# A change to a kernel

A Trainium2 kernel in Tile. Each change is traced through the code before it is run; then its result is given, and at the end why.

## The inputs

From the reference program:

~~~python
D_MODEL = 1024
BATCH = 1
SEQ = 1024
DEPTH = 1
RET_HEADS = 4
RET_DK = 256
RET_DV = 512
RET_CHUNK = 128
RET_QK_W = RET_HEADS * RET_DK
RET_V_W = RET_HEADS * RET_DV
ATT_GROUPS = ((128, 1), (512, 4), (2048, 16))
N_ATT_GROUPS = len(ATT_GROUPS)
ATT_HEADS_PER_GROUP = 4
ATT_HEAD_DIM = 128
ATT_GROUP_W = ATT_HEADS_PER_GROUP * ATT_HEAD_DIM
N_ATT_HEADS = N_ATT_GROUPS * ATT_HEADS_PER_GROUP
REL_BUCKETS = 32
REL_MAX_DIST = 2048
D_FF = 4 * D_MODEL
N_BRANCHES = 2
RMS_EPS = 1e-6
GN_EPS = 1e-5
ROPE_BASE = 10000.0
IN_SIZES = ([RET_QK_W, RET_QK_W, RET_V_W, RET_V_W]
            + [ATT_GROUP_W] * (3 * N_ATT_GROUPS)
            + [D_MODEL] * N_BRANCHES)
IN_COLS = sum(IN_SIZES)
IN_OFFSETS = [sum(IN_SIZES[:i + 1]) for i in range(len(IN_SIZES) - 1)]
kernel_name = "hybrid_retention_dilated_attn_block"
_drawn_inputs = setup_inputs
def setup_inputs(seed: int = 0) -> dict:
    key = jax.random.key(seed)
    ks = jax.random.split(key, 18)
    nrm = jax.random.normal
    f32 = jnp.float32
    return {
        "x": nrm(ks[0], (BATCH, SEQ, D_MODEL), f32),
        "c": nrm(ks[1], (BATCH, D_MODEL), f32),
        "w_ada": nrm(ks[2], (DEPTH, D_MODEL, 6 * D_MODEL), f32) * D_MODEL ** -0.5,
        "b_ada": nrm(ks[3], (DEPTH, 6 * D_MODEL), f32) * 0.02,
        "norm1_g": 1.0 + 0.02 * nrm(ks[4], (DEPTH, D_MODEL), f32),
        "w_in": nrm(ks[5], (DEPTH, D_MODEL, IN_COLS), f32) * D_MODEL ** -0.5,
        "rel_bias": nrm(ks[6], (REL_BUCKETS, N_ATT_HEADS), f32) * 0.5,
        "ret_gn_g": 1.0 + 0.02 * nrm(ks[7], (DEPTH, RET_V_W), f32),
        "ret_gn_b": 0.02 * nrm(ks[8], (DEPTH, RET_V_W), f32),
        "w_ret_out": nrm(ks[9], (DEPTH, RET_V_W, D_MODEL), f32) * RET_V_W ** -0.5,
        "w_att_out": nrm(ks[10], (DEPTH, ATT_GROUP_W, D_MODEL), f32) * ATT_GROUP_W ** -0.5,
        "w_o": nrm(ks[11], (DEPTH, D_MODEL, D_MODEL), f32) * D_MODEL ** -0.5,
        "norm2_g": 1.0 + 0.02 * nrm(ks[12], (DEPTH, D_MODEL), f32),
        "w_ff1": nrm(ks[13], (DEPTH, D_MODEL, D_FF), f32) * D_MODEL ** -0.5,
        "w_ff2": nrm(ks[14], (DEPTH, D_FF, D_MODEL), f32) * D_FF ** -0.5,
        "norm_f_g": 1.0 + 0.02 * nrm(ks[15], (D_MODEL,), f32),
    }
def setup_inputs(seed=0):
    import zlib
    import numpy as np
    out = dict(_drawn_inputs(seed))
    spreads = {}
    factors = {'norm1_g': 5.291,
     'ret_gn_g': 21.418,
     'ret_gn_b': 21.525,
     'norm2_g': 13.749,
     'norm_f_g': 21.063,
     'rel_bias': 14.762}
    for name, (base, spread) in spreads.items():
        noise = np.random.default_rng([zlib.crc32(name.encode()), seed]).standard_normal(out[name].shape)
        drawn = base * np.exp(spread * noise) if base else spread * noise
        out[name] = __import__('jax').numpy.asarray(drawn.astype(out[name].dtype))
    for name, factor in factors.items():
        out[name] = (out[name] * factor).astype(out[name].dtype)
    return out
~~~

## The kernel

This version passes the check below. Parts that the changes do not touch are left out, as marked.

~~~python
import itertools
import math
from contextlib import ExitStack
import numpy as np
import concourse.bass as bass
import concourse.tile as tile
from concourse import mybir
from concourse._compat import with_exitstack
F32 = mybir.dt.float32
F32R = mybir.dt.float32r
AF = mybir.ActivationFunctionType
ALU = mybir.AluOpType
AX = mybir.AxisListType
P = 128
D = 1024
S = 1024
NK = D // P
H = 4
C = 128
NC = S // C
DV = 512
DFF = 4096
NEG = -1e30
RMS_EPS = 1e-6
GN_EPS = 1e-5
QSCALE = 128 ** -0.5
GROUPS = ((128, 1), (512, 4), (2048, 16))
COVER = ((0, 1, 2, 3), (4, 5, 6), (9,))
GATES = tuple(i for i in range(16) if not any(i in c for c in COVER))
# ... lines 30 to 37 stand in the diff
VC_N1 = 0
VC_N2 = 8
VC_NF = 16
VC_BADA = 24
VC_GNG = 72
VC_GNB = 88
VC_W = 104
class Steps:
# ... lines 46 to 49 left out
    def mark(self):
        self.marks.append(sum(len(loads) for loads, _, _ in self.steps))
    def add(self, body, loads=(), manual=False):
        self.steps.append((list(loads), body, manual))
    def run(self, pre):
        nc = self.nc
        flat = [ld for loads, _, _ in self.steps for ld in loads]
        raws = {}
        state = {"issued": 0, "used": 0, "hold": len(flat)}
        def issue(hold=None):
            state["hold"] = hold or state["hold"]
            while state["issued"] < min(state["hold"], state["used"] + self.depth):
                i = state["issued"]
                raw = self.pool.tile([P, 1024], F32, tag="raw", name=f"raw{i}")
                src = flat[i][0]
# ... lines 65 to 67 left out
        results = [[] for _ in self.steps]
        def weights_of(s):
            return sum(getattr(p, "weight", False) for _, p in self.steps[s][0])
        def prepare(s, room, only=False):
# ... lines 72 to 74 left out
            while len(results[s]) < len(loads):
# ... lines 76 to 80 left out
                elif only:
# ... lines 82 to 84 left out
                results[s].append(prep(raws.pop(state["used"])))
                state["used"] += 1
                issue()
        pre(issue, lambda room: prepare(0, room), self.marks + [len(flat)])
        for s, (loads, body, manual) in enumerate(self.steps):
# ... lines 90 to 92 left out
            if manual:
                body(lambda room=3 - mine, only=False: prepare(s + 1, room, only), *args)
            else:
                room = 3 - max(mine, 1)
                for t in (s + 1, s + 2):
                    if t < len(self.steps) and self.steps[t][2] and not self.steps[t][0]:
                        break
                    if t < len(self.steps) and room > 0:
                        done = sum(getattr(p, "weight", False) for _, p in self.steps[t][0][:len(results[t])])
# ... lines 102 to 107 left out
def block_kernel(ctx, tc, io, stop=None, dbg=None):
    nc = tc.nc
    ctx.enter_context(tc.manual_schedule())
    def fv(t):
        return t.bitcast(F32)
    dram = ctx.enter_context(tc.tile_pool(name="dram", bufs=1, space=bass.MemoryType.DRAM))
    cst = ctx.enter_context(tc.tile_pool(name="cst", bufs=1))
# ... lines 115 to 126 left out
    def ps_mm(name):
        return PS["p"].tile([P, 2, 512], F32, tag="mm", bufs=2, name=name)
    def ps_s(name, shape=(P, 512)):
        return PS["p"].tile(list(shape), F32, tag="s", bufs=PS["n"], name=name)
    vec = cst.tile([P, VC_W], F32, name="vec")
    ct = cst.tile([P, CS_W], F32, name="ct")
    mods = cst.tile([P, 48], F32, name="mods")
# ... lines 134 to 140 stand in the diff
    gnv = gnt[:, :32], gnt[:, 32:]
    ident = ct[:, CS_ID:CS_ID + P]
    ones = ct[:, CS_ONE:CS_ONE + 1]
    mhalf = ct[:, CS_MH:CS_MH + 8]
    SH1, SC1, G1, SH2, SC2, G2 = (8 * i for i in range(6))
    steps = Steps(nc, wraw, 3)
    def split_w(raw):
        hi = whl.tile([P, 1024], F32R, tag="wh", name=raw.name + "h")
        lo = whl.tile([P, 1024], F32R, tag="wl", name=raw.name + "l")
        nc.scalar.copy(hi, raw)
# ... lines 151 to 153 left out
    def mm3(outs, w, xs, first, last, skip=False):
        wh, wl = w
        for o, (xh, xl) in zip(outs, xs):
            nc.tensor.matmul(o, wl, xh, start=first, stop=False, skip_group_check=skip)
        for o, (xh, xl) in zip(outs, xs):
            nc.tensor.matmul(o, wh, xl, start=False, stop=False, skip_group_check=skip)
        for o, (xh, xl) in zip(outs, xs):
            nc.tensor.matmul(o, wh, xh, start=False, stop=last, skip_group_check=skip)
# ... lines 162 to 166 left out
    class Blocks:
# ... lines 168 to 172 left out
        def prep(self, *items):
            for q, n in items:
# ... lines 175 to 186 left out
                kind = self.slots.pop(0)
                t = self.place(kind, f"{self.name}w{q}{n}")
                nc.scalar.copy(t[:, :512], src)
# ... lines 190 to 192 left out
        def flush(self):
            if self.low:
                _, _, t, src = self.low
                self.low = None
                nc.vector.tensor_sub(t[:, 512:], src, fv(t[:, :512]))
        def mm(self, q, n, ms=range(4)):
# ... lines 199 to 202 left out
            if ps[bank] is None:
                ps[bank] = ps_s(f"{self.name}p{q}{bank}")
            t, kind = self.w[q, n]
            for m in ms:
                mm3([ps[bank]], (t[:, m * P:m * P + P], t[:, 512 + m * P:512 + m * P + P]), [self.x[OPERAND[n], m]],
                    m == 0 and n not in ("12", "s4", "22"), m == 3, True)
            if ms[-1] == 3 and self.kept(kind):
                self.slots.append(kind)
        def post(self, q, n):
            a, d, b, c = self.ps[q]
            if n == "11":
                self.t[q] = self.temps(f"{self.name}t{q}")
                nc.scalar.copy(self.t[q][0], a)
# ... lines 216 to 221 left out
            elif n == "12":
                self.out(q, "11", a)
            elif n == "22":
                self.out(q, "21", c, u)
            elif n == "s4":
                self.out(q, "12", u, d)
        def run(self, items, sums, before=lambda q, n: None, after=lambda q, n: None, ahead=()):
            items_ahead = lambda i: i + 1 < len(items) and items[i + 1][1] in ahead
            for i, (q, n) in enumerate(items):
# ... lines 231 to 233 left out
                    self.post(q, n)
                while sums and len(self.slots) > 1:
                    self.prep(sums.pop(0))
                if not items_ahead(i):
                    self.flush()
                if n not in ahead:
                    self.post(q, n)
# ... lines 241 to 246 stand in the diff
    hl = [hpool.tile([P, S], F32R, name=f"hl{k}") for k in range(NK)]
    def halves(h, l):
        return [(h[:, :512], l[:, :512]), (h[:, 512:], l[:, 512:])]
    hx = [halves(hh[k], hl[k]) for k in range(NK)]
    decay = right0.tile([P, H * C], F32, name="decay")
    cs = right0.tile([P, 2, S], F32, name="cossin")
    x_ctx = ExitStack()
# ... lines 254 to 261 left out
    bias_d = [[dram.tile([P, 384], F32, name=f"biasd{g}_{a}") for a in range(4)] for g in range(3)]
    early = {}
    def early_load(k):
        for i in (SC1 + k, SH1 + k):
            early[i] = x4(f"em{i}")
            nc.sync.dma_start(early[i], io["w_ada"][i])
        nc.sync.dma_start(xt[k], io["xT"][k])
    def rstd_rows(acc, name, pool, meanwhile=None):
        nb = acc.shape[1] // P
        ss = ps_s(name + "ss")
        for b in range(nb):
# ... lines 273 to 275 left out
        return rstd_of(ss[:, :nb], name, pool)
    def rstd_of(ss, name, pool):
        nb = ss.shape[1]
        rs = pool.tile([P, 8], F32, tag="rs", bufs=2, name=name + "rs")
        nc.vector.tensor_scalar(rs[:, :nb], ss, 1.0 / D, RMS_EPS, op0=ALU.mult, op1=ALU.add)
        nc.gpsimd.tensor_tensor(rs[:, :nb], rs[:, :nb], mhalf[:, :nb], op=ALU.pow)
        return rs
    def rstd_bcast(rs, b0, nb, name):
        rb = ps_s(name + "rb")
        for b in range(nb):
            nc.tensor.matmul(rb[:, b * P:(b + 1) * P], rs[:, b0 + b:b0 + b + 1].to_broadcast([P, P]),
                             ident, start=True, stop=True)
        return rb[:, :nb * P]
# ... lines 289 to 295 left out
    def startup(issue, prepare, limits):
# ... lines 297 to 301 left out
        nc.sync.dma_start(crow, io["c"])
        xn = [x4(f"xn{b}") for b in range(NC)]
        for b in range(NC):
            nc.sync.dma_start(xn[b], io["x"][b])
            if b == 1:
                nc.sync.dma_start(rel[:32], io["rel_bias"])
                for g in range(3):
                    nc.sync.dma_start(bias_cut(onehot, g)[:33], io["onehot"][:, 384 * g:384 * g + 384])
# ... lines 310 to 351 left out
    def mod_prep(i):
        def prep(raw):
            nc.vector.scalar_tensor_tensor(raw, raw, 1.0, cb, op0=ALU.mult, op1=ALU.mult,
                                           accum_out=mods[:, i:i + 1])
            nc.vector.tensor_add(mods[:, i:i + 1], mods[:, i:i + 1], vec[:, VC_BADA + i:VC_BADA + i + 1])
        return prep
    def mod_load(i):
        return io["w_ada"][i], mod_prep(i)
    def h1_mods(k):
        sh = mods[:, SH1 + k:SH1 + k + 1]
# ... lines 362 to 382 left out
        for i, _ in enumerate(gen):
# ... lines 384 to 387 left out
        for _ in gen:
# ... lines 389 to 391 left out
        for i, _ in enumerate(main):
# ... lines 393 to 398 left out
    R = {}
    def open_ret():
        x_ctx.close()
        R["p"] = ret_ctx.enter_context(tc.tile_pool(name="ret", bufs=1, reuse_waits="tile"))
        R["state"] = R["p"].tile([P, 2, DV], F32, name="state")
        R["sh"] = R["p"].tile([P, 2, DV], F32R, name="stateh")
        R["sl"] = R["p"].tile([P, 2, DV], F32R, name="statel")
    def etile(name, dt=F32):
        return R["p"].tile([P, 1024], dt, tag="E", bufs=12, name=name)
# ... lines 408 to 432 left out
    def dma_sum(out, x, y):
        flat = lambda t: t.rearrange("p a b -> p (a b)").rearrange("p (a b) -> p a b", b=2048)
        nc.gpsimd.dma_start(flat(out), flat(x))
        nc.gpsimd.dma_start(flat(out), flat(y), accum_op=ALU.add, max_dma_last_dim=8192)
# ... lines 437 to 446 left out
    hd = {}
    NG = H * NC
    qk_d = [dram.tile([P, 4, S], F32, name=f"qkd{h}") for h in range(H)]
    v_d = [dram.tile([P, NC, 2, DV], F32, name=f"vd{h}") for h in range(H)]
    def fetch(i):
        h, c = divmod(i, NC)
        if i > 1:
            hd["qk", i] = R["p"].tile([P, 4, C], F32, tag="qk", bufs=4, name=f"qk{h}{c}")
# ... lines 455 to 465 left out
        hd["v", i] = v
        nc.sync.dma_start(fv(v), v_d[h][:, c])
    def flat(ps):
        return ps.rearrange("p a b -> p (a b)")
    def jit_qk(i):
        src = hd["qk", i]
        if i > 1:
            t = R["p"].tile([P, 2, 4, C], F32R, tag="j", bufs=2, name=f"j{i}")
# ... lines 474 to 476 left out
        nc.scalar.copy(t[:, 0], src)
        nc.gpsimd.tensor_sub(t[:, 1], src, fv(t[:, 0]))
        hd["j", i] = t
    def s_kt(i):
        p = R["p"]
        g = i
        h, c = divmod(g, NC)
        t = hd["j", g]
        ps = ps_s(f"sT{h}{c}")
        for i in range(2):
            nc.tensor.matmul(ps[:, :2 * C], t[:, 0, 2 + i, :], t[:, :, i, :], start=i == 0, stop=False,
                             skip_group_check=True)
            nc.tensor.matmul(ps[:, :C], t[:, 1, 2 + i, :], t[:, 0, i, :], start=False, stop=i == 1,
                             skip_group_check=True)
        pk = ps_s(f"kT{h}{c}", (P, 2, P)) if c < NC - 1 else None
        if pk is not None:
            for i in range(2):
                nc.tensor.transpose(pk[:, i, :], hd["qk", g][:, 2 + i], ident)
        sm = p.tile([P, C], F32, tag="sm", bufs=1, name=f"sm{h}{c}")
        smh = p.tile([P, C], F32R, tag="smh", bufs=2, name=f"smh{h}{c}")
        sml = p.tile([P, C], F32R, tag="sml", bufs=2, name=f"sml{h}{c}")
        nc.scalar.copy(sm, ps[:, :C])
        nc.vector.tensor_add(sm, sm, ps[:, C:2 * C])
        nc.vector.tensor_mul(sm, sm, decay[:, h * C:(h + 1) * C])
        nc.scalar.copy(smh, sm)
        nc.vector.tensor_sub(sml, sm, fv(smh))
        hd["s", g] = (smh, sml)
        if pk is not None:
            kd = ct[:, CS_KDEC + h:CS_KDEC + h + 1]
            kh = p.tile([P, 2, P], F32R, tag="kh", bufs=1, name=f"kh{h}{c}")
            kl = p.tile([P, 2, P], F32R, tag="kl", bufs=1, name=f"kl{h}{c}")
            nc.scalar.mul(kh, pk, kd)
            nc.vector.scalar_tensor_tensor(flat(kl), flat(pk), kd, fv(flat(kh)), op0=ALU.mult, op1=ALU.subtract)
            hd["k", g] = (kh, kl)
    def on_T(h, c):
        po = ps_s(f"oT{h}{c}", (P, 4, P))
        on = hd["o", h, c]
        if c == 0:
            hd["on", h] = [etile(f"on{h}{e}") for e in range(4)]
        for e in range(4):
            nc.tensor.transpose(po[:, e, :], on[:, e * P:(e + 1) * P], ident)
        for e in range(4):
            nc.scalar.copy(hd["on", h][e][:, c * C:(c + 1) * C], po[:, e, :])
    def u_final(h, es=range(4)):
        for e in es:
            i = h * 4 + e
            t = hd["on", h][e]
            for hf in range(2):
                neg = 16 if hf == i % 2 else 0
                b = t[:, 512 * hf:512 * hf + 512]
                nc.scalar.activation(b, b, AF.Identity, scale=gnv[0][:, neg + i:neg + i + 1],
# ... lines 528 to 533 stand in the diff
        if g + 3 < NG:
            fetch(g + 3)
        if c % 4 == 0:
            hd["rgw"] = w
            hd["rgp"] = ps_mm(f"rg{h}{c}")
        if c in (4, 5):
            hd["srg", h, c - 2] = etile(f"srg{h}{c - 2}")
            nc.sync.dma_start(hd["srg", h, c - 2], srg_d[h][c - 4])
        ks = range(2 * (c % 4), 2 * (c % 4) + 2)
        if g == 0:
# ... lines 544 to 564 stand in the diff
        po = ps_s(f"o{h}{c}")
        if c > 0:
            t = hd["j", g]
            for i in range(2):
# ... lines 569 to 577 stand in the diff
            on_T(*divmod(g - 1, NC))
        if g > 0:
            proj_mm(hd["rgp"], hd["rgw"], ks[1:])
        bn = p.tile([P, 6], F32, tag="bn", bufs=2, name=f"bn{h}{c}")
        ba = p.tile([P, 2], F32, tag="ba", bufs=2, name=f"ba{h}{c}")
# ... lines 583 to 594 stand in the diff
        if h > 0 and c < 4:
            u_final(h - 1, (c,))
    def wsplit(ap):
        return ap, split_w
    va_d = [dram.tile([S, 512], F32, name=f"vad{g}") for g in range(3)]
    aq_d = {(p, g, a): dram.tile([P, S], F32, name=f"aqd{p}{g}{a}") for p in range(2) for g in range(3) for a in range(2)}
    h12_d = [dram.tile([P, 2, 512], F32, name=f"h12d{m}") for m in range(4)]
    av = {}
    def av_k(g, k, w):
        ws = slice((k % 2) * 512, (k % 2) * 512 + 512)
        if k == 0:
            av[g] = [ps_s(f"av{g}{c}") for c in range(NC)]
# ... lines 607 to 612 left out
        for group in groups:
            for c in range(NC):
                for x, j in group:
                    nc.tensor.matmul(av[g][c], x[k][:, c * C:(c + 1) * C], w[j][:, ws], start=k == 0 and (x, j) == parts[0],
                                     stop=k == NK - 1 and (x, j) == parts[2], skip_group_check=True)
        for c in range(NC) if k == NK - 1 else ():
            if c % 2 == 0:
                t = x4(f"avo{g}{c}")
            o = t[:, DV * (c % 2):DV * (c % 2) + DV]
            nc.scalar.copy(o, av[g][c])
            nc.sync.dma_start(va_d[g][c * C:(c + 1) * C], o)
    def split_first(raw):
        hi = whl.tile([P, 1024], F32R, tag="wh", name=raw.name + "h")
        lo = whl.tile([P, 1024], F32R, tag="wl", name=raw.name + "l")
        nc.scalar.copy(hi, raw)
        first["lows"].append(lambda: nc.vector.tensor_sub(lo, raw, fv(hi)))
        return hi, lo
    split_first.weight = True
    def av_first(kk):
        def body(ahead, w):
            for k in (2 * kk, 2 * kk + 1):
                if k == 0:
                    for j, rb in enumerate(first["rb"]):
                        nc.scalar.copy(rb1[:, 512 * j:512 * j + 512], rb)
                if k % 2 == 0:
                    ahead(1)
                if k + 1 < NK:
                    h1_mods(k + 1)
                    h1_scale(k + 1)
                    if first["lows"]:
                        first["lows"].pop(0)()
# ... lines 644 to 646 left out
                    elif k + 2 < NK:
# ... lines 648 to 671 left out
    def sums_of_h(name):
        low = None
        for m in range(4):
# ... lines 675 to 677 left out
            sh = mods[:, SH1 + k:SH1 + k + 1]
# ... lines 679 to 699 left out
    def av_step(g, kk):
        def body(w):
            if (g, kk) == (1, 0):
# ... lines 703 to 705 left out
                sh = mods[:, SH1:SH1 + NK].rearrange("p (m j) -> p m j", j=2)
# ... lines 707 to 725 left out
    PAIRS = [{"r": r_pairs, "a": a_pairs, "g": g_pairs, "s": s_pairs}[i].pop(0) for i in "rsrarsrarsrarsraggagga"]
# ... lines 727 to 729 left out
        pair = PAIRS[q]
# ... lines 731 to 747 left out
        pair = PAIRS[q]
# ... lines 749 to 775 left out
    def rotate(q):
        _, t, h = PAIRS[q]
# ... lines 778 to 791 left out
    def queries_keys(ahead):
        sums_of_h("t4")
        for _ in range(4):
# ... lines 795 to 804 left out
        def after(q, n):
# ... lines 806 to 809 left out
            if n == ORDER[-1] and PAIRS[q][0] == "r":
                while turns:
                    drain(turns.pop())
# ... lines 813 to 819 left out
        while turns:
            drain(turns.pop())
        values(ahead)
    VPLAN = {"11": ("11", 1, "a"), "12": ("21", 1, "b"), "s1": ("t1", 1, "c"), "s2": ("t2", -1, "a"),
             "s3": ("t3", -1, "a"), "22": ("t4", -1, "a"), "s4": ("22", 1, "c")}
    VSEQ = [(hp, n) for hp in range(2) for n in VPLAN]
# ... lines 826 to 829 left out
    def v_load(i):
        hp, n = VSEQ[i]
# ... lines 832 to 834 left out
    def v_w(i, j):
        lo, hi, sign = V["w", i, j], v_place(i, "h", j), float(VPLAN[VSEQ[i][1]][1])
        nc.scalar.activation(hi, fv(lo), AF.Copy, scale=sign)
        V["w", i, j] = hi, lo
        V["low", i, j] = lo, hi, sign
    def v_low(i, j):
        lo, hi, sign = V.pop(("low", i, j))
        if sign > 0:
            nc.vector.tensor_sub(lo, fv(lo), fv(hi))
        else:
            nc.vector.scalar_tensor_tensor(lo, fv(lo), -1.0, fv(hi), op0=ALU.mult, op1=ALU.subtract)
    def v_mm(i, p):
        hp, n = VSEQ[i]
        x, _, bank = VPLAN[n]
        new = n in ("11", "12", "s1")
        if new:
            V["ps", bank, p] = ps_s(f"v{bank}{hp}{p}")
        for m in range(4):
            xh, xl = (t[:, p * P:p * P + P] for t in XA[x, m])
            wh, wl = (t[:, 512 * (m % 2):512 * (m % 2) + 512] for t in V["w", i, m // 2])
            mm3([V["ps", bank, p]], (xh, xl), [(wh, wl)], new and m == 0, m == 3, True)
    def v_post(i, p):
        hp, n = VSEQ[i]
# ... lines 858 to 861 left out
        if n in ("11", "s2"):
            nc.scalar.copy(r1, ps)
# ... lines 864 to 868 left out
        if n != "s4" and i > len(VSEQ) - 4:
            t = x4(f"vo{i}{p}", F32R).rearrange("p (a b) -> p a b", a=2)
        elif n != "s4":
            t = wraw.tile([P, 2, DV], F32R, tag="raw", name=f"vo{i}{p}")
        if n == "22":
            nc.scalar.mul(t[:, 0], ps, -1.0)
            nc.vector.scalar_tensor_tensor(t[:, 1], ps, -1.0, fv(t[:, 0]), op0=ALU.mult, op1=ALU.subtract)
        else:
            src, dst = {"12": (r1, r1), "s3": (r2, r2), "s4": (r1, r2)}[n]
            (nc.vector.tensor_sub if n == "s3" else nc.vector.tensor_add)(dst, src, ps)
            nc.scalar.copy(t[:, 0], dst)
# ... lines 880 to 885 stand in the diff
            v_low(0, j)
# ... lines 887 to 892 stand in the diff
                    v_post(*V["post"].pop())
                V["post"].append((i, p))
                if p < 2 and i < last:
                    v_w(i + 1, p)
                    if p:
# ... lines 898 to 903 stand in the diff
                    first["release"]()
                if i == last - 1 and p in (1, 2):
                    jit_qk(p - 1)
                if i == last - 1 and p == 3:
                    ahead(2)
                if i == last and p == 0:
# ... lines 910 to 912 left out
        v_post(*V["post"].pop())
# ... lines 914 to 916 left out
        s_kt(0)
        banks(False)
    for kk in range(4):
        steps.add(av_first(kk), [(io["w_av"][kk], split_first)], manual=True)
    for g in (1, 2):
        for kk in range(4):
# ... lines 923 to 935 stand in the diff
    def open_att():
        ret_ctx.close()
        r0.close()
        A["r1"] = right_ctx.enter_context(tc.tile_pool(name="right1", bufs=1, side="right", reuse_waits="tile"))
        A["p"] = att_ctx.enter_context(tc.tile_pool(name="att", bufs=1, reuse_waits="tile"))
    def ring(name, dt=F32R):
# ... lines 942 to 956 left out
    def by_blocks(ps, g):
        v = flat(ps)
# ... lines 959 to 974 left out
    def bias_load(pair):
        bt = A["p"].tile([P, 1280], F32, tag="bias", name=f"bias{pair}")
        A["bias"] = bt
# ... lines 978 to 988 left out
    def bias_of(g, a, full):
        bt = A["bias"]
# ... lines 991 to 994 left out
    def q_prep(pair, g, a):
        def prep(raw):
            hi, lo = ring(f"qh{pair}{g}{a}"), ring(f"ql{pair}{g}{a}")
            nc.scalar.mul(hi, raw, QSCALE)
            nc.vector.scalar_tensor_tensor(lo, raw, QSCALE, fv(hi), op0=ALU.mult, op1=ALU.subtract)
            A["q", g, a] = (hi, lo)
        return prep
# ... lines 1002 to 1007 left out
    def scores_gen(pair, g, a):
        p = A["p"]
        (qh, ql), (kh, kl) = A["q", g, a], A["k", g, a]
        t = p.tile([P, GW[g]], F32, tag=f"P{g}", bufs=2, name=f"P{pair}{g}{a}")
        A["P", g, a] = t
        for bank in SB[g]:
# ... lines 1014 to 1023 left out
            if all(x[1] == n for x in cols):
# ... lines 1025 to 1032 left out
                nb = len(bank)
# ... lines 1034 to 1039 left out
    def scores_end(pair, g, a):
        p, t, st = A["p"], A["P", g, a], A["st"]
        if g == 0:
            nc.vector.reduce_max(st[:, g, 0:1, a], t[:, 0:128], axis=AX.X)
            nc.vector.reduce_max(st[:, g, 1:8, a], t[:, 128:].rearrange("p (b x) -> p b x", b=7), axis=AX.X)
        elif g == 1:
            tv = t.rearrange("p (r x) -> p r x", r=4)
            sv = st[:, g].rearrange("p (r n) x -> p r n x", n=2)
            nc.vector.reduce_max(sv[:, :, 0, a], tv[:, :, 0:128], axis=AX.X)
            nc.vector.reduce_max(sv[:, :, 1, a], tv[:, :, 128:384], axis=AX.X)
        else:
            nc.vector.reduce_max(st[:, g, :, a], t.rearrange("p (b x) -> p b x", b=8), axis=AX.X)
        ng = p.tile([P, 8], F32, tag="ng", bufs=2, name=f"ng{pair}{g}{a}")
        nc.vector.tensor_scalar_mul(ng, st[:, g, :, a], -1.0)
        for blk in range(8):
            v = pslice(g, t, blk)[0]
            nc.scalar.activation(v, v, AF.Exp, bias=ng[:, blk:blk + 1], accum_out=st[:, g, blk, 2 + a:3 + a])
    def v_rows(pair, g, j):
# ... lines 1058 to 1060 left out
        elif g == 1:
# ... lines 1062 to 1069 left out
    def v_fetch(pair, g):
        for j in range(2):
            lo = A["l", g, j] = v_tile(pair, g, j, "vl")
            nc.sync.dma_start(fv(lo).rearrange("p (a b) -> p a b", a=4), v_rows(pair, g, j))
    def v_split(pair, g):
        for j in range(2):
            lo = A["l", g, j]
            hi = v_tile(pair, g, j, "vh")
            nc.scalar.copy(hi, fv(lo))
# ... lines 1079 to 1085 left out
    def natural(t, g, x):
        if g == 0:
            ap = [[x, P], [P * x, 8], [1, x]]
        elif g == 1:
# ... lines 1090 to 1095 left out
    def stats_out(pair, g):
        if g == 1:
            A["stn"] = A["p"].tile([P, 3, 8, 4], F32, tag="stn", name=f"stn{pair}")
        d = dram.tile([S, 4], F32, name=f"std{pair}{g}")
        nc.sync.dma_start(natural(d, g, 4), blocks(A["st"][:, g], g))
        nc.sync.dma_start(A["stn"][:, g], natural(d, 0, 4))
    def weights(pair):
        p, st = A["p"], A["st"]
# ... lines 1104 to 1109 stand in the diff
        for g in range(3):
# ... lines 1111 to 1120 stand in the diff
        A["w", 0] = wt[:, 0]
        ds = [dram.tile([S, 2], F32, name=f"wtd{pair}{g}") for g in (1, 2)]
        for g in (1, 2):
            nc.sync.dma_start(natural(ds[g - 1], 0, 2), wt[:, g])
        for g in (1, 2):
            nc.sync.dma_start(blocks(wg[:, g - 1], g), natural(ds[g - 1], g, 2))
            A["w", g] = wg[:, g - 1]
# ... lines 1128 to 1142 left out
    def pv_tr(pair, g, a, bank):
        p, t = A["p"], A["P", g, a]
        pt = ps_s(f"pt{pair}{g}{a}{bank[0]}")
        for i, (q, half, k) in enumerate(bank):
# ... lines 1147 to 1150 left out
        nc.scalar.copy(ph[:, :n], pt[:, :n])
        nc.vector.tensor_sub(pl[:, :n], pt[:, :n], fv(ph[:, :n]))
        return ph, pl
    def pv_mm(g, a, bank, pt, acc, seen):
        ph, pl = pt
        runs = []
        for i, (q, half, k) in enumerate(bank):
            if runs and runs[-1][2] == k and q == runs[-1][1] + runs[-1][3] and q % 4 != 0:
                runs[-1][3] += 1
            else:
                runs.append([i, q, k, 1])
        for i, q, k, n in runs:
            cs = slice(i * 128, (i + n) * 128)
# ... lines 1164 to 1168 left out
            nc.tensor.matmul(o, v[1], ph[:, cs], start=first, stop=False, skip_group_check=True)
            nc.tensor.matmul(o, v[0], pl[:, cs], start=False, stop=False, skip_group_check=True)
            nc.tensor.matmul(o, v[0], ph[:, cs], start=False, stop=True, skip_group_check=True)
    def pv_end(pair, g, a, acc):
        f = flat(acc)
        sumt = A["P", 0, a][:, :1024]
        if g == 0:
            nc.scalar.copy(sumt, f)
# ... lines 1177 to 1180 left out
        if g == 2:
# ... lines 1182 to 1184 left out
            nc.scalar.copy(ah, sumt)
            nc.vector.tensor_sub(al, sumt, fv(ah))
            A["att", h] = (ah, al)
    def pv(pair, *groups):
# ... lines 1189 to 1191 left out
        def mm(g, a, bank, pt):
            if (g, a) not in accs:
                accs[g, a] = (ps_mm(f"pv{pair}{g}{a}"), set())
# ... lines 1195 to 1199 left out
        for item in items:
            if item[2] is PT[item[0]][0]:
                del A["scaled", item[0], item[1]]
            queue.append((*item, pv_tr(pair, *item)))
            yield item is items[2]
            if len(queue) == 3:
                yield mm(*queue.pop(0))
# ... lines 1207 to 1219 left out
    combos = [(g, a) for g in (1, 2, 0) for a in range(2)]
    def att_step(pair, i):
        g, a = combos[i]
        def body(*args):
            ps = ps_mm(f"ak{pair}{i}")
            gen = proj_gen(ps, args[-1])
            if i == len(combos) - 1:
                v_fetch(pair, 0)
            if i > 0:
                last = combos[i - 1]
                weave(gen, NK, scores_gen(pair, *last), len(SB[last[0]]), lag=2)
            elif pair == 0:
# ... lines 1232 to 1237 stand in the diff
                result_sums()
                open_att()
                args[0](3)
            else:
                weave_pv(at(gen, 0, lambda: v_split(0, 2)), NK - 1, 0, 2)
            if i == 0:
                A["st"] = A["p"].tile([P, 3, 8, 4], F32, tag="st", name=f"st{pair}")
                bias_load(pair)
            k_split(pair, g, a, ps)
            if i > 0:
                scores_end(pair, *last)
                if last[1] == 1:
                    stats_out(pair, last[0])
        return body
    def cover_step(pair, n):
        i = COVER[pair][n]
        def body(*args):
            ps = ps_mm(f"gate0{i}")
            gen = proj_gen(ps, args[-1])
            if n == 0:
                v_fetch(pair, 1)
                weave(gen, 6, scores_gen(pair, *combos[-1]), len(SB[0]), lag=2, rest=False)
                drain(gen)
                scores_end(pair, *combos[-1])
# ... lines 1262 to 1264 left out
            elif n == 1:
                drain(at(gen, 4, lambda: v_split(pair, 0)))
            elif n == 2:
# ... lines 1268 to 1275 left out
                t = A["r1"].tile([P, S], F32, tag="att", bufs=8, name=f"g0{i}s")
            else:
                t = ring(f"g0{i}s", F32)
            nc.scalar.activation(t, flat(ps), AF.Sigmoid)
            nc.sync.dma_start(gate_d[i], t)
        return body
    for pair in range(2):
# ... lines 1283 to 1290 stand in the diff
            steps.add(cover_step(pair, n), more + [wsplit(io["w_gate"][len(COVER[0]) * pair + n])], manual=n == 2)
    G = {}
    gate_ctx = ExitStack()
    mh_ctx = ExitStack()
    def gate_step(w):
        ps = ps_mm("gate9")
# ... lines 1297 to 1302 left out
        nc.scalar.activation(t, flat(ps), AF.Sigmoid)
# ... lines 1304 to 1310 left out
    steps.add(gate_step, [wsplit(io["w_gate"][len(COVER[0] + COVER[1])])])
    def open_mh():
        hpool_ctx.close()
        G["mh"] = mh_ctx.enter_context(tc.tile_pool(name="mh", bufs=1, reuse_waits="tile"))
        nc.vector.scalar_tensor_tensor(a2, mods[:, SC2:SC2 + NK], 1.0, vec[:, VC_N2:VC_N2 + NK],
                                       op0=ALU.add, op1=ALU.mult)
        G["mp"] = mh_ctx.enter_context(tc.tile_pool(name="mp", bufs=1, reuse_waits="tile"))
        sh = mods[:, SH2:SH2 + NK].rearrange("p (m j) -> p m j", j=2)
        nc.vector.tensor_sub(dsh, sh[:, :, 0], sh[:, :, 1])
    def mh(name):
        return G["mh"].tile([P, 512], F32R, tag="mh", bufs=32, name=name)
    def k4_mm(ps, w, f, xs, ks=range(4)):
        for k in ks:
            mm3(ps if isinstance(ps, list) else [ps[:, 0, :], ps[:, 1, :]], wk(w, 4 * f + k), xs[k], k == 0, k == 3)
    def att_out_step(j):
        def body(w):
# ... lines 1327 to 1330 left out
            pss = [ps_mm(f"ao{j}{f}") for f in range(2)]
# ... lines 1332 to 1342 left out
            for f in range(2):
# ... lines 1344 to 1346 left out
                nc.vector.tensor_mul(m, m, flat(ps))
# ... lines 1348 to 1351 left out
    Q = {"ps": {}, "post": [], "last": [], "todo": []}
# ... lines 1353 to 1496 left out
    steps.add(ret_out, manual=True)
# ... lines 1498 to 1619 left out
    def x_split(name, m, src, pool, tag, bufs, k=None):
# ... lines 1621 to 1629 left out
        sh = mods[:, SH2 + k:SH2 + k + 1]
        nc.scalar.activation(hi, src, AF.Identity, bias=sh)
# ... lines 1632 to 1801 left out
        _, bank, (r, t), sign = PLAN[SEQ[i][1]]
# ... lines 1803 to 1934 left out
    steps.add(ff1, manual=True)
    steps.add(ff2_blocks, manual=True)
    behind = []
    for c in range(2 * NS, 7):
        for j in range(4):
            steps.add(ff2(c, j), [wsplit(io["w_ff2"][4 * (c - 2 * NS) + j])] + behind)
            behind = [(a_d[4 * c + 4 + j], a_prep(4 * c + 4 + j))]
    for r in range(3):
        for j in range(4):
            steps.add(ff2_last(r, j), behind + [(io["w_ff2"][28 - 8 * NS + j], last_prep(j))] if r == 0 else [])
# ... lines 1945 to 1950 left out
def _cols(w):
    k, n = w.shape
    return np.ascontiguousarray(w.reshape(k // P, P, n // P, P).transpose(2, 1, 0, 3)).reshape(n // P, P, -1)
def _pairs(w):
    k, n = w.shape
    t = w.reshape(k // 256, 2, P, n // 256, 2, P).transpose(3, 4, 2, 1, 0, 5)
    return np.ascontiguousarray(t).reshape(n // P, P, -1)
def _k4(w):
    k = w.shape[0]
    t = w.reshape(k // 512, 4, P, 4, 2, P).transpose(0, 3, 2, 4, 1, 5)
    return np.ascontiguousarray(t).reshape(k // 512 * 4, P, 1024)
def _quads(w):
    k = w.shape[0]
    t = w.reshape(k // 1024, 4, 2, P, 2, 2, 2, P).transpose(0, 6, 2, 4, 3, 5, 1, 7)
    return np.ascontiguousarray(t).reshape(-1, P, 1024)
def _blocks(w):
    t = _quads(w).reshape(2, 4, 2, P, 1024).transpose(1, 3, 0, 2, 4)
    return np.ascontiguousarray(t.reshape(4, P, 4, 1024).transpose(0, 2, 1, 3))
def _vblocks(w):
    t = w.reshape(4, 2, P, 2, 2, 512).transpose(4, 1, 2, 3, 0, 5)
    return np.ascontiguousarray(t.reshape(4, P, 4, 1024).transpose(0, 2, 1, 3))
def _vcols(w, width):
# ... lines 1973 to 1975 left out
    return np.ascontiguousarray(t).reshape(n * (NK // kk), P, 1024)
def _vec(v):
    return np.asarray(v).reshape(-1, P).T
def _constants():
    f = np.float32
    half = 128
    inv = (f(10000.0) ** (-np.arange(half, dtype=f) / f(half))).astype(f)
    ang = inv[:, None] * np.arange(S, dtype=f)[None, :]
    cossin = np.stack([np.cos(ang), np.sin(ang)], axis=1).astype(f)
    cst = np.zeros((P, CS_W), f)
    decay = np.zeros((P, H * C), f)
    cst[:, CS_ID:CS_ID + P] = np.eye(P, dtype=f)
    i = np.arange(C, dtype=np.float64)
    for h in range(H):
        lg = math.log(GAMMA[h])
# ... lines 1991 to 1998 stand in the diff
        large = 16 + (np.log(np.maximum(d, 1).astype(f) / f(16)) / f(math.log(2048 / 16)) * f(16)).astype(np.int32)
        return np.where(d < 16, d, np.minimum(large, 31))
    onehot = np.zeros((33, 3, 384), f)
    y = np.arange(384)
    m = 255 - y
    for g, (win, dil) in enumerate(GROUPS):
        if g < 2:
            ok, dist = (m >= 0) & (m <= 128), np.clip(m, 0, 128) * dil
        else:
            ok, dist = (m >= 0) & (m <= 127) & (m % 2 == 0), np.clip(m, 0, 127) // 2 * dil
        onehot[bucket(dist), g, y] = 1.0
        onehot[32, g, ~ok] = NEG
    return {"cossin": cossin, "cst": cst, "decay": decay, "onehot": onehot.reshape(33, -1)}
def pack(x, c, w_ada, b_ada, norm1_g, w_in, rel_bias, ret_gn_g, ret_gn_b,
         w_ret_out, w_att_out, w_o, norm2_g, w_ff1, w_ff2, norm_f_g):
    A = np.asarray
# ... lines 2015 to 2017 left out
    gates = lambda js: np.concatenate([w[:, 10752 + P * j:10752 + P * j + P] for j in js], axis=1)
    a = {
        "xT": np.ascontiguousarray(A(x)[0].T).reshape(NK, P, S),
        "c": A(c).reshape(1, D),
        "x": A(x)[0].reshape(NC, P, D),
        "w_ada": np.ascontiguousarray(A(w_ada)[0].T).reshape(48, P, D),
        "vec": np.ascontiguousarray(np.concatenate(
# ... lines 2025 to 2046 left out
def kernel(**inputs):
# ... lines 2048 to 2051 left out
    arrays, io = {}, {}
    for name, a in packed.items():
        arrays[f"in_{name}_dram"] = a
        io[name] = nc.dram_tensor(f"in_{name}_dram", a.shape, mybir.dt.from_np(a.dtype), kind="ExternalInput").ap()
    io["out"] = nc.dram_tensor("out_0_dram", (NK, P, S), F32, kind="ExternalOutput").ap()
    with tile.TileContext(nc) as tc:
        block_kernel(tc, io)
# ... lines 2059 to 2061 left out
~~~

## The check

Each version is built for the chip and then run in the instruction-level simulator with its race detector on. The run must end, and the outputs must be finite and agree with the reference within bounds. A version can fail by a data race, a semaphore race, a deadlock, NaN or inf, wrong values, a read of memory that it has not written, or a refusal by the build. The simulator fills memory that was never written with NaN and refuses most reads of bytes that still belong to an earlier tile. Tile gives a tile its slot at its first write; tiles of one tag take their slots in the order in which the code first writes them, while other ready work may be reordered; a deadlock over slots is found when the kernel is built.

## Change 1, to the kernel above

~~~diff
--- before.py
+++ after.py
@@ -30,8 +30,7 @@
 GAMMA = [1.0 - 2.0 ** (-5.0 - h) for h in range(H)]
 CS_ID = 0
 CS_KDEC = 128
-CS_QD = 132
-CS_QD2 = 136
+CS_EPS = 132
 CS_ONE = 140
 CS_MH = 141
 CS_W = 149
@@ -134,7 +133,6 @@
     a1 = cst.tile([P, NK], F32, name="a1")
     a2 = cst.tile([P, NK], F32, name="a2")
     dsh = cst.tile([P, NK // 2], F32, name="dsh")
-    cb = cst.tile([P, 1024], F32, name="cb")
     pad = cst.tile([P, 2 * NK], F32, name="ng2")
     ng2 = pad[:, :NK]
     gnt = cst.tile([P, 64], F32, name="gnt")
@@ -241,6 +239,7 @@
                 after(q, n)
     r0 = ExitStack()
     right0 = r0.enter_context(tc.tile_pool(name="right0", bufs=1, side="right"))
+    cb = right0.tile([P, 1024], F32, name="cb")
     hpool_ctx = ExitStack()
     hpool = hpool_ctx.enter_context(tc.tile_pool(name="hpool", bufs=1))
     hh = [hpool.tile([P, S], F32R, name=f"hh{k}") for k in range(NK)]
@@ -528,6 +527,14 @@
                                      bias=gnv[1][:, neg + i:neg + i + 1])
             nc.vector.tensor_mul(t, t, hd["srg", h, e])
             nc.sync.dma_start(y_d[:, 2 * (i % 2):2 * (i % 2) + 2, i // 2], t.rearrange("p (t x) -> p t x", t=2))
+    def normed(g):
+        h, c = divmod(g, NC)
+        po, ba, gr = hd["o", h, c]
+        nb = R["p"].tile([P, 1], F32, tag="nb", bufs=2, name=f"nb{h}{c}")
+        nc.vector.scalar_tensor_tensor(nb, ba[:, 0:1], -1.0, gr, op0=ALU.mult, op1=ALU.mult)
+        on = R["p"].tile([P, DV], F32, tag="on", bufs=1, name=f"onm{h}{c}")
+        nc.scalar.activation(on, po, AF.Identity, scale=gr, bias=nb)
+        hd["o", h, c] = on
     def chunk(h, c, ahead, w=None):
         p = R["p"]
         g = NC * h + c
@@ -544,21 +551,20 @@
             proj_mm(hd["rgp"], hd["rgw"], ks)
         vh, vl = hd["v", g][:, 0], hd["v", g][:, 1]
         st, sh, sl = R["state"], R["sh"], R["sl"]
-        kvs = []
         if c < NC - 1:
             kh, kl = hd["k", g]
+            kv = ps_mm(f"kv{h}{c}")
             for i in range(2):
-                kv = ps_s(f"kv{h}{c}{i}")
-                mm3([kv], (kh[:, i, :], kl[:, i, :]), [(vh, vl)], True, True)
-                kvs.append(kv)
+                mm3([kv[:, i]], (kh[:, i, :], kl[:, i, :]), [(vh, vl)], True, True)
         if g > 0:
             proj_mm(hd["rgp"], hd["rgw"], ks[:1])
-        for i, kv in enumerate(kvs):
-            if c == 0:
-                nc.vector.tensor_copy(st[:, i, :], kv)
-            else:
-                nc.vector.scalar_tensor_tensor(st[:, i, :], st[:, i, :], float(GAMMA[h] ** C), kv,
-                                               op0=ALU.mult, op1=ALU.add)
+        if c == 0:
+            nc.vector.tensor_copy(flat(st), flat(kv))
+        elif c < NC - 1:
+            nc.vector.scalar_tensor_tensor(flat(st), flat(st), float(GAMMA[h] ** C), flat(kv),
+                                           op0=ALU.mult, op1=ALU.add)
+        if g > 0:
+            normed(g - 1)
         ahead(2)
         if g + 1 < NG:
             s_kt(g + 1)
@@ -569,9 +575,8 @@
                 mm3([po], (t[:, 0, i, :], t[:, 1, i, :]), [(sh[:, i, :], sl[:, i, :])], i == 0, False)
         mm3([po], hd["s", g], [(vh, vl)], c == 0, True)
         if c < NC - 1:
-            for i in range(2):
-                nc.scalar.copy(sh[:, i, :], st[:, i, :])
-                nc.vector.tensor_sub(sl[:, i, :], st[:, i, :], fv(sh[:, i, :]))
+            nc.scalar.copy(flat(sh), flat(st))
+            nc.vector.tensor_sub(flat(sl), flat(st), fv(flat(sh)))
         if g + 2 < NG:
             jit_qk(g + 2)
         if g > 0:
@@ -583,12 +588,9 @@
         gr = p.tile([P, 1], F32, tag="gr", bufs=2, name=f"gr{h}{c}")
         nc.vector.bn_stats(bn, po)
         nc.vector.bn_aggr(ba, bn)
-        nc.vector.tensor_scalar(gr, ba[:, 1:2], ct[:, CS_QD2 + h:CS_QD2 + h + 1], GN_EPS, op0=ALU.mult, op1=ALU.add)
+        nc.vector.tensor_add(gr, ba[:, 1:2], ct[:, CS_EPS + h:CS_EPS + h + 1])
         nc.gpsimd.tensor_tensor(gr, gr, mhalf[:, 0:1], op=ALU.pow)
-        nc.vector.tensor_mul(gr, gr, ct[:, CS_QD + h:CS_QD + h + 1])
-        on = p.tile([P, DV], F32, tag="on", bufs=1, name=f"onm{h}{c}")
-        nc.vector.tensor_scalar(on, po, ba[:, 0:1], gr, op0=ALU.subtract, op1=ALU.mult)
-        hd["o", h, c] = on
+        hd["o", h, c] = po, ba, gr
         if c % 4 == 3:
             hd["srg", h, c // 4] = etile(f"srg{h}{c // 4}")
             nc.scalar.activation(hd["srg", h, c // 4], flat(hd["rgp"]), AF.Silu)
@@ -880,6 +882,13 @@
             nc.vector.tensor_sub(t[:, 1], dst, fv(t[:, 0]))
         blk = {"12": "11", "s4": "12", "s3": "22", "22": "21"}[n]
         nc.sync.dma_start(v_d[2 * hp + int(blk[0]) - 1][:, p + 4 * (int(blk[1]) - 1)], fv(t))
+    later_mods = [G1 + k for k in range(NK)] + [SH2 + k for k in range(NK)] + \
+                 [SC2 + k for k in range(NK)] + [G2 + k for k in range(NK)]
+    def v_mod(i):
+        t, j = cs[:, i % 2], VMODS[i]
+        nc.vector.scalar_tensor_tensor(t, t, 1.0, cb, op0=ALU.mult, op1=ALU.mult, accum_out=mods[:, j:j + 1])
+        nc.vector.tensor_add(mods[:, j:j + 1], mods[:, j:j + 1], vec[:, VC_BADA + j:VC_BADA + j + 1])
+    VMODS = [later_mods.pop(0) for _ in range(len(VSEQ) - 1)]
     def values(ahead):
         last = len(VSEQ) - 1
         for j in range(2):
@@ -887,6 +896,8 @@
         for i, (hp, n) in enumerate(VSEQ):
             if i + 2 <= last:
                 v_load(i + 2)
+            if i < last:
+                nc.sync.dma_start(cs[:, i % 2], io["w_ada"][VMODS[i]])
             for p in range(4):
                 v_mm(i, p)
                 if V["post"]:
@@ -898,6 +909,8 @@
                         v_low(i + 1, 0)
                 if p == 2 and i < last:
                     v_low(i + 1, 1)
+                if p == 3 and i > 0:
+                    v_mod(i - 1)
                 if i == last - 2 and p == 2:
                     fetch(0)
                 if i == last - 2 and p == 3:
@@ -923,13 +936,11 @@
             steps.add(av_step(g, kk), [(io["w_av"][4 * g + kk], split_first if (g, kk) == (1, 0) else split_w)])
     steps.mark()
     steps.add(queries_keys, manual=True)
-    later_mods = [G1 + k for k in range(NK)] + [SH2 + k for k in range(NK)] + \
-                 [SC2 + k for k in range(NK)] + [G2 + k for k in range(NK)]
     for h in range(H):
         for c in range(NC):
             steps.add((lambda h, c: lambda ahead, *w: chunk(h, c, ahead, *w))(h, c),
                       ([wsplit(io["w_rg"][2 * h + c // 4])] if c % 4 == 0 else []) +
-                      ([mod_load(later_mods.pop(0))] if c in (2, 5, 7) else []), manual=True)
+                      ([mod_load(later_mods.pop(0))] if c in ((1, 2, 3, 5, 6) if h < 3 else (1, 3, 5, 6)) else []), manual=True)
     A = {}
     att_ctx = ExitStack()
     right_ctx = ExitStack()
@@ -1104,6 +1115,8 @@
         stn = [st[:, 0], A["stn"][:, 1], A["stn"][:, 2]]
         mx = p.tile([P, 8, 2], F32, tag="mx", name=f"mx{pair}")
         wt = p.tile([P, 3, 8, 2], F32, tag="wt", name=f"wt{pair}")
+        pr = p.tile([P, 3, 8, 2], F32, tag="pr", name=f"pr{pair}")
+        sm = p.tile([P, 8, 2], F32, tag="ssum", name=f"ssum{pair}")
         wg = p.tile([P, 2, 8, 2], F32, tag="wg", name=f"wg{pair}")
         nc.vector.tensor_max(mx, stn[0][:, :, 0:2], stn[1][:, :, 0:2])
         nc.vector.tensor_max(mx, mx, stn[2][:, :, 0:2])
@@ -1111,10 +1124,9 @@
             nc.vector.tensor_sub(wt[:, g], stn[g][:, :, 0:2], mx)
         nc.scalar.activation(wt, wt, AF.Exp)
         for g in range(3):
-            nc.vector.tensor_mul(stn[g][:, :, 2:4], wt[:, g], stn[g][:, :, 2:4])
-        sm = mx
-        nc.vector.tensor_add(sm, stn[0][:, :, 2:4], stn[1][:, :, 2:4])
-        nc.vector.tensor_add(sm, sm, stn[2][:, :, 2:4])
+            nc.vector.tensor_mul(pr[:, g], wt[:, g], stn[g][:, :, 2:4])
+        nc.vector.tensor_add(sm, pr[:, 0], pr[:, 1])
+        nc.vector.tensor_add(sm, sm, pr[:, 2])
         nc.vector.reciprocal(sm, sm)
         for g in range(3):
             nc.vector.tensor_mul(wt[:, g], wt[:, g], sm)
@@ -1232,6 +1244,7 @@
                 args[0](1, True)
                 for _ in range(4):
                     next(gen)
+                normed(NG - 1)
                 on_T(H - 1, NC - 1)
                 drain(gen)
                 u_final(H - 1)
@@ -1283,8 +1296,7 @@
         for i, (g, a) in enumerate(combos):
             steps.add(att_step(pair, i),
                       [wsplit(io["w_ak"][g * 4 + 2 * pair + a])] +
-                      ([(aq_d[pair, *combos[i - 1]], q_prep(pair, *combos[i - 1]))] if i > 0 else []) +
-                      [mod_load(later_mods.pop(0)) for _ in range(2 if i > 0 else 0)],
+                      ([(aq_d[pair, *combos[i - 1]], q_prep(pair, *combos[i - 1]))] if i > 0 else []),
                       manual=i == pair == 0)
         for n in range(len(COVER[pair])):
             more = [(aq_d[pair, *combos[-1]], q_prep(pair, *combos[-1]))] if n == 0 else []
@@ -1991,8 +2003,7 @@
         decay[:, h * C:(h + 1) * C] = \
             np.where(i[None, :] >= i[:, None], np.exp(-lg * (i[:, None] + 1)), 0.0) / 16.0
         cst[:, CS_KDEC + h] = np.exp(lg * (C - 1 - i)) / 16.0
-        cst[:, CS_QD + h] = np.exp(lg * (i + 1))
-        cst[:, CS_QD2 + h] = np.exp(2 * lg * (i + 1))
+        cst[:, CS_EPS + h] = GN_EPS * np.exp(-2 * lg * (i + 1))
     cst[:, CS_ONE] = 1.0
     cst[:, CS_MH:CS_MH + 8] = -0.5
     def bucket(d):
~~~

### Trace

1. Hunks in order.
 - Constants: `CS_QD` (132) and `CS_QD2` (136) go; `CS_EPS = 132` arrives.
 - `cb` [P,1024] F32, 4096 B per partition, moves from pool `cst` to `right0`.
 - New `normed(g)`: tile `nb` (tag "nb", bufs 2) and the write of `on` (tag "on", bufs 1), now by ScalarE.
 - `chunk`: the kv pair becomes one `ps_mm` tile (tag "mm", two banks). The state update, copy and subtraction run over 1024 columns. `po` now lives into the next chunk.
 - The statistics use `CS_EPS`, and `hd["o", h, c]` holds a tuple.
 - `values`: 13 w_ada rows are loaded into `cs`, and `v_mod` multiplies them by `cb`.
 - The mod loads are redistributed, and the attention steps lose theirs.
 - `weights`: new tiles "pr" and "ssum".
 - `att_step` calls `normed(NG - 1)`.
 - `_constants`: a new formula for the eps columns.

2. Constants. `CS_EPS + h` covers 132 to 135. Columns 136 to 139 stay zero, and `CS_ONE = 140` does not move. Old: (var·q² + eps)^-0.5 · q, with q = exp(lg(i+1)). Dividing through by q² gives (var + eps·exp(-2lg(i+1)))^-0.5, which is what `tensor_add` followed by `pow` forms. For h=0, i=127 the added term is about 1e-5 · 0.96875^-256, near 0.034, which is finite. The arithmetic agrees.

3. Is `cb` alive at every reader? Its pool opens before `steps` run, so the startup code and the closures see the new name. `r0.close()` sits in `open_att`, inside the first attention step. The printed readers are `v_mod`, before the chunks, and `mod_prep`. The last mod load belongs to chunk (3,6), and its results must exist before that chunk's body runs. No attention step requests a mod now. `right1`, which takes over that side, has `reuse_waits="tile"`. Space: 4096 B leave `cst` and 4096 B enter `right0`, both live together until `open_att`; after that the sum is lower.

4. Count of mods. `VSEQ` has 2·7 = 14 entries, so `VMODS` pops 13. Chunks pop 5·3 + 4 = 19. 13 + 19 = 32 = 4·8, the length of `later_mods`. No `pop` meets an empty list, and no column stays unwritten. At c in (1,2,3,5,6) there is at most one load and no weight, so `chunk`'s optional `w` takes at most one value and is used only at c % 4 == 0. In the attention steps `args[-1]` must still be the weight; fewer loads with no result cannot displace it.

5. `cs` as staging: does RoPE still need it? In `queries_keys`, `while turns: drain(turns.pop())` stands before `values(ahead)`, so the printed rotations are traced before the first overwrite, and Tile orders that DMA after those reads.
 - i=0: DMA into `cs[:, 0]`.
 - i=1: DMA into `cs[:, 1]`; at p=3, `v_mod(0)` reads `cs[:, 0]`.
 - i=2: DMA into `cs[:, 0]`, held behind `v_mod(0)`; at p=3, `v_mod(1)`.
 - i=12: DMA into `cs[:, 0]` with `VMODS[12]`; `v_mod(11)` reads `cs[:, 1]`.
 - i=13: no DMA; `v_mod(12)` reads `cs[:, 0]`.

 Parities and indices match, and every access depends only on earlier code. The shape [P,1024] equals a w_ada row. The VectorE form is that of `mod_prep`: both SBUF inputs start at partition 0, so the different-quadrant hang does not arise.

6. Does kv in tag "mm" deadlock against `rgp`? "mm" has two slots. `rgp` keeps one from chunk c=0 to the Silu at c=3. At c=0 the first writes are `rgp`, then kv(0). kv(1) needs a slot while `rgp` is open; kv(0)'s is returned by `tensor_copy(flat(st), flat(kv))` in chunk 0. Slots come from a free pool rather than a fixed rotation, so kv(1) and kv(2) reuse that one. At c=4, kv(4) is written before the new `rgp`; both the old `rgp` (Silu in chunk 3) and kv(3) have been released by earlier instructions. At c=7 there is no kv. No wait points forward.

7. The kv matmuls. `kv[:, i]` is 512 fp32, exactly one bank, and each `mm3` begins with start=True there. The Trainium skill's PSUM page says `first_mm` clears only its own 2 KiB bank, so i=1 does not disturb i=0. The VectorE read `flat(kv)` covers both banks, after both groups; `st` is in SBUF, so there is only one PSUM input. `kv` is bound whenever c < 7, and both branches that use it satisfy that.

8. State order. `st` is updated before `po`, but `po` reads `sh`/`sl`, refreshed only after the `po` matmuls by `nc.scalar.copy(flat(sh), flat(st))`. The old order is retained, and c=7 changes nothing.

9. `po` held longer. From the write of po(g) to `normed(g)` in chunk g+1, the only new "s" tile in printed code is oT(g-1). `normed(g)` precedes `s_kt(g+2)`, so sT, kT and the next `po` come after its release. The two kv tiles have left this tag. For g=31, `normed(NG - 1)` runs in the first attention step after four `next(gen)`, before `open_att()` closes pool "ret"; the tiles exist and `on_T(H - 1, NC - 1)` follows.

10. Small tiles across chunks. `ba` and `gr` have two slots: those of g are read in chunk g+1 before those of g+1 are written. `on` has one: on(g) waits for the transposes of on(g-1), one chunk earlier. `on_T(g-1)` reads `hd["o", h, c]`; `normed(g-1)`, earlier in the same chunk, replaced the tuple by the tile. First trip g=0: both calls are skipped. g=1: `normed(0)`, then `on_T(0,0)`.

11. Operands in `normed`. `nb` = -mean·gr, and `on` = gr·po + nb, equal to the former (po - mean)·gr. ScalarE computes func(scale·in + bias) and takes [P,1] pointers; it may read PSUM. The pow on GpSimd touches SBUF only, and its result is ordered to ScalarE by Tile.

12. `weights`. `pr` is [P,3,8,2], 192 B, and `sm` 64 B. Each `pr[:, g]` is written before the adds, and `sm` before `reciprocal`. `mx` is no longer overwritten, which only removes a hazard. Growth is below the 4 KiB freed. Whether omitted lines use tag "pr" cannot be seen.

13. Weighing. No printed line gives a fault. The riskiest new access is kv sharing two "mm" slots with the long-lived `rgp`; it closes with the state update that reads `flat(kv)` in the same chunk. Next is the overwrite of `cs`, closed by the drain loop ahead of `values(ahead)`. The remaining doubt is omitted code that might use `cb` late, and the exact space. The forecast is that the version should pass.

Verdict before the run: it passes the check (chance of passing: 86 in 100).

### Result

The version passed the check.

## Why change 1 passed

A near version read memory that it had not written, or went out of bounds:

~~~text
RuntimeError: Attempt to read data for sbuf tensor mods_73 (id: 8) accessed memory that's partially uninitialized
~~~

From that version to this one:

~~~diff
--- before.py
+++ after.py
@@ -889,5 +889,5 @@
         nc.vector.scalar_tensor_tensor(t, t, 1.0, cb, op0=ALU.mult, op1=ALU.mult, accum_out=mods[:, j:j + 1])
         nc.vector.tensor_add(mods[:, j:j + 1], mods[:, j:j + 1], vec[:, VC_BADA + j:VC_BADA + j + 1])
-    VMODS = [later_mods.pop(0) for _ in range(14)]
+    VMODS = [later_mods.pop(0) for _ in range(len(VSEQ) - 1)]
     def values(ahead):
         last = len(VSEQ) - 1
@@ -897,5 +897,6 @@
             if i + 2 <= last:
                 v_load(i + 2)
-            nc.sync.dma_start(cs[:, i % 2], io["w_ada"][VMODS[i]])
+            if i < last:
+                nc.sync.dma_start(cs[:, i % 2], io["w_ada"][VMODS[i]])
             for p in range(4):
                 v_mm(i, p)
@@ -940,5 +941,5 @@
             steps.add((lambda h, c: lambda ahead, *w: chunk(h, c, ahead, *w))(h, c),
                       ([wsplit(io["w_rg"][2 * h + c // 4])] if c % 4 == 0 else []) +
-                      ([mod_load(later_mods.pop(0))] if c in ((1, 2, 3, 5, 6) if h < 2 else (1, 3, 5, 6)) else []), manual=True)
+                      ([mod_load(later_mods.pop(0))] if c in ((1, 2, 3, 5, 6) if h < 3 else (1, 3, 5, 6)) else []), manual=True)
     A = {}
     att_ctx = ExitStack()
~~~

The likeliest break was in sharing out the 32 columns of `later_mods`: taking a column off the list is not the same as writing it. `v_mod(i - 1)` runs at `if p == 3 and i > 0`, so i = 1 to 13 gives `VMODS[0]` to `VMODS[12]`: 13 columns. `len(VSEQ) - 1` is 13, and the chunks pop 5·3 + 4 = 19, so all 32 are popped and each is also multiplied by `cb` into `mods`.

The near version popped 14, and its chunks 5·2 + 4·2 = 18. The list still emptied at 32, and a fourteenth row was loaded into `cs`, but no call `v_mod(13)` existed. `VMODS[13]` is `SH2 + 5`, so that column of `mods` was never written. This matches "partially uninitialized" for `mods_73`. The message names no reader. Of the printed reads, the `dsh` subtraction over `mods[:, SH2:SH2 + NK]` in `open_mh` covers the column and is a likely one.

The deciding rule comes from the code (pops must equal multiplies) and from the check's rule against reading unwritten memory. `if i < last` matches the loads to the shorter list.

On a chip. No chip run of this version is shown, and a pass in the simulator leaves that open.

The trace in hindsight. The trip by hand in step 5, ending at i=13 with `v_mod(12)` and no DMA, decided it. Together with step 4's 13 + 19 = 32 it closes the real risk. Step 4's count alone would not, since the near version also sums to 32.

Step 6 is false in "At c=0 the first writes are `rgp`, then kv(0)": that holds only for g=0. At g = 8, 16 and 24 the kv matmuls come before `proj_mm(hd["rgp"], hd["rgw"], ks[:1])`. Its conclusion is unharmed.

Step 4's view of the step arguments rested on left-out lines of `Steps.run`. The pass settles, for the checker, the doubts on late use of `cb`, the tag "pr" and the space.

To carry over. When work is moved from one list of consumers to another, count the calls that write each result, not only the pops: a loop that runs one step behind its loads serves one item fewer unless a tail call is added.
